# A change to a kernel

A Trainium2 kernel in raw Bass. Each change is traced through the code before it is run; then its result is given, and at the end why.

## The inputs

From the reference program:

~~~python
D_MODEL = 2048
BATCH = 1
SEQ = 512
DEPTH = 2
CHUNK = 64
HEAD_DIM = 64
D_MIX = D_MODEL
A_HEADS = (D_MIX // 2) // HEAD_DIM
A_WIDTH = A_HEADS * HEAD_DIM
A_LEFT_CHUNKS = 8
A_BAND = (A_LEFT_CHUNKS + 1) * CHUNK
MAX_REL_DIST = 128
B_HEADS = (D_MIX - A_WIDTH) // HEAD_DIM
B_WIDTH = B_HEADS * HEAD_DIM
B_KV_HEADS = max(1, B_HEADS // 8)
B_KV_WIDTH = B_KV_HEADS * HEAD_DIM
B_WINDOW = 128
B_BAND_CHUNKS = max(1, B_WINDOW // CHUNK)
B_BAND = B_BAND_CHUNKS * CHUNK
ROPE_THETA = 10000.0
EPS = 1e-6
NEG = -1e30
COL_SIZES = [A_WIDTH, A_WIDTH, A_WIDTH, A_WIDTH, B_WIDTH, B_KV_WIDTH, B_KV_WIDTH, B_WIDTH]
D_IN = sum(COL_SIZES)
SPLITS = [int(v) for v in np.cumsum(COL_SIZES)[:-1]]
kernel_name = "hybrid_chunked_relbias_swa_sink_gated"
_drawn_inputs = setup_inputs
def setup_inputs(seed: int = 0) -> dict:
    key = jax.random.key(seed)
    ks = jax.random.split(key, 8)
    x = jax.random.normal(ks[0], (BATCH, SEQ, D_MODEL), jnp.float32)
    norm_g = 1.0 + 0.02 * jax.random.normal(ks[1], (DEPTH, D_MODEL), jnp.float32)
    w_in = jax.random.normal(ks[2], (DEPTH, D_MODEL, D_IN), jnp.float32) * (D_MODEL ** -0.5)
    a_rel_bias = 0.1 * jax.random.normal(ks[3], (DEPTH, A_HEADS, 2 * MAX_REL_DIST + 1), jnp.float32)
    b_sinks = 0.5 * jax.random.normal(ks[4], (DEPTH, B_HEADS), jnp.float32)
    w_out = jax.random.normal(ks[5], (DEPTH, D_MIX, D_MODEL), jnp.float32) * (D_MIX ** -0.5)
    final_norm_g = 1.0 + 0.02 * jax.random.normal(ks[6], (D_MODEL,), jnp.float32)
    return {"x": x, "norm_g": norm_g, "w_in": w_in, "a_rel_bias": a_rel_bias,
            "b_sinks": b_sinks, "w_out": w_out, "final_norm_g": final_norm_g}
def setup_inputs(seed=0):
    import zlib
    import numpy as np
    out = dict(_drawn_inputs(seed))
    spreads = {}
    factors = {'norm_g': 8.0, 'a_rel_bias': 8.0, 'b_sinks': 8.0, 'final_norm_g': 2.79}
    for name, (base, spread) in spreads.items():
        noise = np.random.default_rng([zlib.crc32(name.encode()), seed]).standard_normal(out[name].shape)
        drawn = base * np.exp(spread * noise) if base else spread * noise
        out[name] = __import__('jax').numpy.asarray(drawn.astype(out[name].dtype))
    for name, factor in factors.items():
        out[name] = (out[name] * factor).astype(out[name].dtype)
    return out
~~~

## The kernel

This version passes the check below. Parts that the changes do not touch are left out, as marked.

~~~python
from contextlib import ExitStack
import numpy as np
import concourse.bass as bass
from concourse import mybir
F32 = mybir.dt.float32
F32R = mybir.dt.float32r
ALU = mybir.AluOpType
ACT = mybir.ActivationFunctionType
P = 128
SEQ = 512
D_MODEL = 2048
DEPTH = 2
# ... lines 13 to 24 left out
QT = SEQ // P
PAIRS = A_WIDTH // P
# ... lines 27 to 37 left out
V_LAYER = PAIRS + 1
# ... lines 39 to 43 left out
SUM_K = 5
CHUNKS = (("s", 0), ("s", 1), ("s", 2), ("s", 3), ("s", 4), ("p", 0), ("p", 1), ("p", 2))
BLOCKS = 7 * P
PLAIN = 4 * P
N_PLAIN = KT // 2 - SUM_K
SUM_PLACES = 3
SUM_TURNS = tuple(len(range(p, SUM_K, SUM_PLACES)) for p in range(SUM_PLACES))
PLAIN_FIRST = (SUM_PLACES * BLOCKS, SUM_PLACES * BLOCKS + PLAIN, SUM_PLACES * BLOCKS - PLAIN)
W11, W12, S3, W22, S1, S2, S4 = range(7)
IN_SUM_K = 4
IN_CHUNKS = (("p", 0), ("p", 1), ("s", 0), ("s", 1), ("s", 2), ("s", 3), ("p", 2), ("p", 3))
IN_PAIRS = 2 * (PAIRS - 1)
IN_PLACE = (0, 1, 2, 3, 4, 1, 2, 3)
IN_FIRST = (0, PLAIN, PLAIN + BLOCKS, PLAIN + 2 * BLOCKS, PLAIN + 3 * BLOCKS)
IN_TURNS = (1, 2, 2, 2, 1)
HI_AHEAD = 3
LO_AHEAD = 2
Y_STAGE = 6
# ... lines 62 to 70 stand in the diff
TILES_B = (("q", 2), ("q", 3), ("g", 0), ("q", 4), ("q", 5), ("g", 1), ("q", 6), ("q", 7),
           ("g", 2), ("g", 3), ("g", 4), ("g", 5), ("g", 6), ("g", 7))
POINTS_B = PTS * len(TILES_B)
Q_AT = (12, 24, 38)
GATED_AT = (16, 25, 37, 41, 45, 49, 55, 57)
N_SET = 4
WARM = 17
X_TILES = (1, 1, 2, 2, 2, 4, 4)
X_FIRST = tuple(sum(X_TILES[:c]) for c in range(len(X_TILES)))
EXT = 640
PT_STEP = 384
PT_A = 1664
Q_B = 2048
ARENA = SEQ * 2 + 2 * PT_A
N_CONST = 6
def trunk(nc, xT, w, rb, sinks, gains, cos, sin, eye, flip, ext, xs, ys, out):
    with ExitStack() as ctx:
        def sb(name, shape, dt=F32):
# ... lines 89 to 99 left out
        with nc.sbuf_tensor("xy", [P, KT, SEQ], F32) as xy:
# ... lines 101 to 108 left out
        probs = sb("probs", [P, 2, SEQ])
        temp = sb("temp", [P, 7, SEQ])
        rstd = sb("rstd", [P, SEQ])
        r_cols = sb("r_cols", [P, QT])
# ... lines 113 to 127 left out
        t_q, t_k, t_sw, t_ot, t_gate, t_graw, t_cos = (temp[:, i, :] for i in range(7))
        t_v = t_q
        res = [t_q, t_k]
        sq = [t_sw, t_ot]
        acc = [t_graw, t_gate]
        ext_sb = temp[0:2 * PAIRS * DEPTH, 0:2, :].rearrange("p a b -> p (a b)")[:, 0:EXT]
        a_v = v_st[:, 0:1024].rearrange("p (t c) -> p t c", t=QT)
        v_own = v_st[:, 0:1024].rearrange("p (g t c) -> p g t c", g=2, t=QT)
        v_shift = v_st[:, 1024:2048].rearrange("p (g t c) -> p g t c", g=2, t=QT)
# ... lines 137 to 248 left out
        def pair_a(L, a):
            return L * (2 * PAIRS) + a
# ... lines 251 to 258 left out
        def tile_b(T, kind, b):
            return T + (A_SLOTS + 4 + TILES_B.index((kind, b)))
# ... lines 261 to 272 left out
        def att_a(L, a):
            return pair_a(L, a), L * V_LAYER + a, step_a(L, a)
        def xy_tile(j):
            if isinstance(j, int):
                return xy[:, j, :]
            return xy[:, bass.ds(j, 1), :].rearrange("p o s -> p (o s)")
        def turned_views(pt, ps, e):
            i = e % QT
            first = pt[:, i * P:(i + 1) * P]
            dst = bass.AP(tensor=first.tensor, offset=first.offset,
                          ap=[list(first.ap[0]), [PT_STEP, i + 1], [1, P]])
            return dst, ps[:, 0:(i + 1) * P].rearrange("p (k c) -> p k c", c=P)
        def low_scores(n):
            out = []
            for j0, nj, keys in runs(n):
                src = ps_s2[:, j0:j0 + nj, :].rearrange("p j (r c) -> p j r c", r=2)[:, :, :, P:P + keys]
                dst = probs[:, n % 2, :].rearrange("p (j r c) -> p j r c", j=2, r=2)[:, j0:j0 + nj, :, 0:keys]
# ... lines 290 to 317 left out
        def block_of(buf, n, b):
            first = n % SUM_PLACES * BLOCKS + b * P
            return buf[:, first:first + P]
        def y_sum(part, j):
# ... lines 322 to 325 left out
            first = (2048 if i == 3 else 0) + (part * 2 + r) * SEQ
            return buf[:, first:first + SEQ]
# ... lines 328 to 331 left out
        w1, w2, u_sum = probs[:, 0, :], probs[:, 1, :], t_cos[:, 0:SEQ // 2]
        def sq_first(j):
            if j % 2:
                return sq[1] if j % 4 == 3 else probs[:, 0, :]
            return sq[0] if j % 4 == 2 else probs[:, 1, :]
        def sq_first_count(j):
            return j // 2 + 1 + (0 if j % 2 else KT // 2)
        def in_place(i):
            kind, n = IN_CHUNKS[i]
            first = IN_FIRST[IN_PLACE[i]]
            return slice(first, first + (BLOCKS if kind == "s" else PLAIN))
        def in_block(buf, i, b):
            first = IN_FIRST[IN_PLACE[i]] + b * P
            return buf[:, first:first + P]
# ... lines 346 to 373 left out
        def _(sp):
# ... lines 375 to 391 left out
            def load_residual(L, j, par):
                with sp.If(L < 1):
                    rows = xT[:, j, :] if isinstance(j, int) else xT[:, bass.ds(j, 1), :].rearrange("p o s -> p (o s)")
# ... lines 395 to 408 left out
            def load_place(l, o, i, lows):
# ... lines 410 to 412 left out
                first = place(i).start
                t, q = divmod(c if kind == "s" else SUM_K + c, PTS)
                sp.dma_start(raw_f[:, first:first + PLAIN], w[n + t][:, q * PLAIN:(q + 1) * PLAIN]
# ... lines 416 to 441 left out
            def load_in(T, L, u, j):
# ... lines 443 to 447 left out
                first = in_place(i).start
                sp.dma_start(raw_f[:, first:first + PLAIN], w_v[bass.ds((T + (j // 8 * 2 + t)) * P, P), q * PLAIN:(q + 1) * PLAIN]
                             ).then_inc(in_raw[IN_PLACE[i]], 16)
            def keep_y(L, a):
                sp.wait_ge(y_done, pair_a(L, a) + 1)
# ... lines 453 to 480 left out
            with sp.Fori(0, DEPTH) as L:
# ... lines 482 to 492 left out
                with sp.Fori(1, PAIRS - 1) as u:
# ... lines 494 to 542 left out
        def _(pe):
# ... lines 544 to 565 left out
            def wait_bank(T, s):
                pe.wait_ge(proj_free, T + (s - 1))
            def turn_v(v):
                pe.wait_ge(proj_free, v)
                for t in range(QT):
                    mm = pe.transpose(ps_o[0][:, t * P:(t + 1) * P], t_v[:, t * P:(t + 1) * P], eye_sb[:, :])
                mm.then_inc(v_turned, 1)
            def scores_a(g, v, e0, e):
                h, i = divmod(e, QT)
# ... lines 575 to 577 left out
                if e >= 1:
                    pe.wait_ge(biased, e0 + e)
# ... lines 580 to 588 left out
            def turn_a(e0, e):
                i = e % QT
                pe.wait_ge(normed, e0 + (e + 1))
                if e >= 1:
                    pe.wait_ge(pt_done, e0 + e)
                for kt in range(i + 1):
                    mm = pe.transpose(ps_t[0][:, kt * P:(kt + 1) * P], probs[:, e % 2, kt * P:(kt + 1) * P],
                                      flip_sb[:, :])
                mm.then_inc(turned, 1)
            def values_a(g, v, e0, h):
# ... lines 599 to 602 left out
                pe.wait_ge(pt_done, e0 + (h + 1) * QT)
                for kt in range(QT - 1):
                    for part in (pt_hi, pt_lo):
                        pe.matmul(ps_o[h][:, kt * P:SEQ], a_v[:, kt, h * P:(h + 1) * P],
                                  part[:, kt * (PT_STEP + P):kt * PT_STEP + SEQ],
                                  start=(kt == 0 and part is pt_hi), stop=(kt == QT - 2 and part is pt_lo))
                pe.matmul(ps_o[1 - h][:, 0:2 * P].rearrange("p (w c) -> p w c", w=2), a_v[:, QT - 1, h * P:(h + 1) * P],
                          pt_last, start=True, stop=True).then_inc(o_done, 1)
            def scores_b(L, n):
# ... lines 612 to 614 left out
                if n == 0:
                    pe.wait_ge(k_done, L * V_LAYER + V_LAYER)
# ... lines 617 to 624 left out
            def turn_b(L, n):
                pe.wait_ge(normed, step_b(L, n) + 1)
                pe.wait_ge(pt_done, step_b(L, n) - 1)
                for j, c, keys in blocks(n):
                    for r in range(2):
                        c0 = j * 256 + r * P
                        mm = pe.transpose(ps_t[n % 2][:, c0:c0 + P], probs[:, n % 2, c0:c0 + P], eye_sb[:, :])
                mm.then_inc(turned, 1)
            def values_b(L, n):
                kv = n // E_B // 2
                if n == 0:
                    pe.wait_ge(v_done, L * V_LAYER + V_LAYER)
# ... lines 637 to 642 left out
                        mm = pe.matmul(ps_o[n % 2][:, j * 256:(j + 1) * 256], v[:, kv, c // 2, :],
                                       pt_b[part][:, n % 2, j * 256:(j + 1) * 256], start=part == 0, stop=part == 1,
                                       skip_group_check=True)
                mm.then_inc(o_done, 1)
            def attend(att, p):
                g, v, e0 = att
                if p in PV_A:
                    values_a(g, v, e0, PV_A.index(p))
                if p in TURN_A:
                    turn_a(e0, TURN_A.index(p))
                if p in SCORES_A:
                    scores_a(g, v, e0, SCORES_A.index(p))
            def attend_b(L, point):
                for n in at_point(point, VALUES_AT):
                    values_b(L, n)
                for n in at_point(point, TURN_AT):
                    turn_b(L, n)
                for n in at_point(point, 0):
# ... lines 661 to 667 stand in the diff
                        if p == TURN_V_AT:
                            turn_v(T)
                        project(T, s, pt)
            def sum_products_in(L, pair, i, n):
                (c1, c2), (pa, pb) = in_banks(pair)
                (c11, c12), (c21, _) = left_right(c1), left_right(c2)
                (p1, p6), (p5, p7) = left_right(pa), left_right(pb)
                h_hi = [left_right(act_hi[:, 2 * n + r, :]) for r in range(2)]
                h_lo = [left_right(act_lo[:, 2 * n + r, :]) for r in range(2)]
                t_hi = [left_right(h_sum(0, 2 * n + r)) for r in range(2)]
                t_lo = [left_right(h_sum(1, 2 * n + r)) for r in range(2)]
                pe.wait_ge(h_sum_lo, (L * IN_SUM_K + n + 1) * 2)
                products = ((c11, W12, h_hi[1][0], h_lo[1][0]), (c12, S4, h_hi[1][1], h_lo[1][1]),
                            (c21, W22, t_hi[1][0], t_lo[1][0]), (p1, W11, h_hi[0][0], h_lo[0][0]),
                            (p5, S1, t_hi[0][0], t_lo[0][0]), (p6, S2, t_hi[1][1], t_lo[1][1]),
                            (p7, S3, t_hi[0][1], t_lo[0][1]))
                for dst, b, hi, lo in products:
                    first = n == 0 and b in (W11, S1)
                    last = n == IN_SUM_K - 1 and dst not in (c11, c12, c21)
                    wh = in_block(hi_f, i, b)
                    pe.matmul(dst, wh, hi, start=first, stop=False, skip_group_check=True)
# ... lines 689 to 691 left out
            def plain_products_in(pair, i, j):
                (c1, c2), _ = in_banks(pair)
                first = in_place(i).start
                for r, dst in enumerate((c1[:, :], c2[:, :])):
                    for k in range(2):
                        row = 2 * IN_SUM_K + 2 * j + k
                        cols = slice(first + (2 * r + k) * P, first + (2 * r + k + 1) * P)
                        last = j == KT // 2 - IN_SUM_K - 1 and k == 1
                        pe.matmul(dst, hi_f[:, cols], act_hi[:, row, :], start=j == 0 and k == 0, stop=False, skip_group_check=True)
                        pe.matmul(dst, hi_f[:, cols], act_lo[:, row, :], start=False, stop=False, skip_group_check=True)
                        mm = pe.matmul(dst, lo_f[:, cols], act_hi[:, row, :], start=False, stop=last, skip_group_check=True)
# ... lines 703 to 706 left out
            def unit_sums(T, L, u, att):
                for p in range(16):
                    attend(att, p)
                    if p == TURN_V_AT:
                        turn_v(T)
                    i = p % 8
                    kind, n = IN_CHUNKS[i]
                    q = pair_in(L, u, p)
                    if i == 0:
                        pe.wait_ge(in_summed, q * 4 + 4)
                    if i == 2:
                        pe.wait_ge(rows_added, q * 2 + (2 * L + 2))
                    pe.wait_ge(w_lo_done, T * PTS + (p + 1))
                    if kind == "s":
                        sum_products_in(L, p // 8, i, n)
                    else:
                        plain_products_in(p // 8, i, n)
# ... lines 724 to 733 left out
            def mean_square(L):
                pe.wait_ge(presum, L * 2 + 2)
                for t in range(QT):
                    mm = pe.matmul(ps_s[0][:, t:t + 1], acc[1][:, t * P:(t + 1) * P], ones_sb[:, 0:1],
                                   start=t == 0, stop=t == QT - 1, skip_group_check=True)
# ... lines 739 to 766 left out
            def sum_products(L, o, n):
# ... lines 768 to 778 left out
                for dst, b, hi, lo in products:
                    first = n == 0 and b in (W11, W12, W22, S1)
                    wh = block_of(hi_f, n, b)
                    mm = pe.matmul(dst, wh, hi, start=first, stop=False, skip_group_check=True)
# ... lines 783 to 786 left out
            def plain_products(L, o, i, j):
                (c1, c2), _ = sum_banks(o)
                first = place(i).start
                for r, dst in enumerate((c1[:, :], c2[:, :])):
                    for k in range(2):
                        row = 2 * SUM_K + 2 * j + k
                        cols = slice(first + (2 * r + k) * P, first + (2 * r + k + 1) * P)
                        mm = pe.matmul(dst, hi_f[:, cols], act_hi[:, row, :], start=False, stop=False, skip_group_check=True)
                        if o == OUT_TILES // 2 - 1 and k == 0 and r == 0:
                            mm.then_inc(rows_done, 1)
                        pe.matmul(dst, hi_f[:, cols], act_lo[:, row, :], start=False, stop=False, skip_group_check=True)
                        mm = pe.matmul(dst, lo_f[:, cols], act_hi[:, row, :], start=False, stop=j == N_PLAIN - 1 and k == 1,
# ... lines 799 to 813 left out
            def spread(L):
                pe.wait_ge(root_done, L + 1)
                for t in range(QT):
# ... lines 817 to 824 left out
            for L in range(DEPTH):
# ... lines 826 to 838 left out
                with pe.Fori(1, PAIRS) as u:
                    unit_sums(T + u * 4, L, u, att_a(L, u - 1))
                pe.wait_ge(in_summed, (L + 1) * (IN_PAIRS * 4) + 4)
                unit(T + A_SLOTS, att_a(L, PAIRS - 1))
# ... lines 843 to 870 left out
        def _(act):
# ... lines 872 to 881 left out
            def hi_v_a(v):
                act.wait_ge(v_turned, v + 1)
                copy(v_st[:, 0:1024].rearrange("p (t r c) -> p t r c", t=QT, c=64)[:, :, 0::3, :],
                     ps_o[0][:, :].rearrange("p (t r c) -> p t r c", t=QT, c=64)).then_inc(v_hi_done, 1)
            def hi_v_b(v):
                act.wait_ge(v_turned, v + 1)
                src = ps_o[0][:, :].rearrange("p (t g c) -> p g t c", t=QT, g=2)
                copy(v_own[:, :, :, 0:64], src)
                copy(v_shift[64:P, :, 1:QT, 0:64], src[0:64, :, 1:QT, :])
                copy(v_shift[0:64, :, 1:QT, 0:64], src[64:P, :, 0:QT - 1, :]).then_inc(v_hi_done, 1)
            def hi_q(src_ready, g):
                src_ready()
                for h in range(2):
                    rows = slice(64 * h, 64 * h + 64)
                    dst = q_st[rows, h, :].rearrange("p (t c) -> p t c", t=QT)
                    src = t_q[rows, :].rearrange("p (t c) -> p t c", t=QT)
# ... lines 898 to 901 left out
                for h in range(2):
                    rows = slice(64 * h, 64 * h + 64)
                    last = copy(q_b[rows, b % 2, :, h, :], t[rows, :].rearrange("p (n c) -> p n c", c=CHUNK), scale=SCALE)
                last.then_inc(q_hi_done, 1)
            def hi_k(src_ready):
                src_ready()
                for h in range(2):
                    for half in range(2):
                        last = copy(k_hi2[64 * half:64 * half + 64, h, :], t_k[64 * h:64 * h + 64, :])
                last.then_inc(k_hi_done, 1)
            def hi_p(g, e0, e):
                if e == QT:
                    act.wait_ge(o_done, g * 2 + 1)
                act.wait_ge(turned, e0 + (e + 1))
                dst, src = turned_views(pt_hi, ps_t[0], e)
                copy(dst, src).then_inc(pt_hi_done, 1)
            def hi_p_b(L, n):
                act.wait_ge(turned, step_b(L, n) + 1)
# ... lines 920 to 932 stand in the diff
                act.wait_ge(s_done, step_b(L, n) + 1)
                for dst, src in low_scores(n):
                    last = copy(dst, src)
                last.then_inc(s_low, 1)
                other()
                act.wait_ge(biased, step_b(L, n) + 1)
                for j, c, keys in blocks(n):
                    for r in range(2):
                        b = j * 2 + r
                        row = probs[:, n % 2, b * P:b * P + keys]
                        nc.scalar.activation(row, row, ACT.Exp, bias=nmax[:, n % 2, b:b + 1], scale=-1.0,
                                             accum_out=psum_e[:, n % 2, b:b + 1])
                for r in range(2):
                    last = nc.scalar.activation(sink_e[:, n % 2, r::2], nmax[:, n % 2, r::2], ACT.Exp,
                                                bias=psink_now[:, r:r + 1])
                last.then_inc(exp_done, 1)
            def half_out(g, h):
                act.wait_ge(o_done, g * 2 + (h + 1))
                copy(t_ot[64 * h:64 * h + 64, :], ps_o[h][64 - 64 * h:128 - 64 * h, :]).then_inc(o_half, 1)
            def half_out_b(L, n):
                act.wait_ge(o_done, out_b(L, n) + 1)
                for h in range(2):
                    last = copy(t_halves(n, slice(64 * h, 64 * h + 64)), out_cols(n, slice(64 - 64 * h, P - 64 * h), h))
                last.then_inc(o_half, 1)
            def gate(tile, dst):
                act.wait_ge(proj_free, tile + 1)
# ... lines 959 to 972 stand in the diff
                for n in at_point(point, TURN_AT):
                    hi_p_b(L, n)
                scores = at_point(point, 0)
                for n in scores:
                    softmax_b(L, n, other)
                if not scores:
                    other()
            def square(L, j, half, par):
                act.wait_ge(x_ready, L * KT + (j + 1))
                act.wait_ge(acc_done[par], L * (KT // 2 - par) + half)
                nc.scalar.activation(sq[par], xy_tile(j), ACT.Square).then_inc(sq_done, 1)
            def scale_h(L, half):
                if half == 0:
                    act.wait_ge(h_lo_done, L * KT + KT)
                    if L > 0:
                        act.wait_ge(x_stored, 16 * OUT_TILES)
                for k in range(IN_SUM_K * half, IN_SUM_K * half + IN_SUM_K):
                    nc.scalar.activation(xy[:, k, :], xy[:, k, :], ACT.Copy,
# ... lines 991 to 997 left out
            def hi_y_sums(L, first, last):
                for n in range(first, last):
# ... lines 1000 to 1058 left out
            def unit_sums(T, L, u, att, g):
                for p in range(16):
                    def other():
                        if isinstance(u, int) and p + HI_AHEAD >= 16:
                            hi_next(tile0(L) + A_SLOTS, L, p + HI_AHEAD - 16)
                        else:
                            hi_in(T, L, u, p + HI_AHEAD)
                    attend(att, p, other)
                    if p == TANH_AT:
                        gate(T - 2, t_gate)
                    if p == TURN_V_AT:
                        hi_v_a(att[1])
                    if p % 8 == SUM_AT:
                        copy_p1(L, u, p)
                    if p == HI_Q_AT:
                        hi_q(lambda: act.wait_ge(proj_free, T + 1), g)
                    if p == HI_K_AT:
                        hi_k(lambda: act.wait_ge(proj_free, T + 2))
            def unit(T, L, att, nxt):
                hi_next(T, L, PTS - 1)
                for s in range(4):
                    for pt in range(PTS):
                        p = s * PTS + pt
                        attend(att, p, lambda: split_w(T, s + 1, pt))
                        if p == TANH_AT:
                            gate(T - 2, t_gate)
                        if p == TURN_V_AT:
                            hi_v_a(att[1])
                        duties(T, L, p, nxt)
            def duties(T, L, p, nxt):
                kind, g = nxt
                if kind == "a_first":
                    if p == 12:
                        hi_q(lambda: act.wait_ge(proj_free, T + 1), g)
# ... lines 1093 to 1099 stand in the diff
            def phase_b(L, T, points, split):
                for point in points:
                    if point == 0:
                        hi_q_b(L, 1, t_k)
                    attend_b(L, point, lambda: split(point))
                    if point == 1:
                        hi_v_b(L * V_LAYER + PAIRS)
                    if point in Q_AT:
                        for i in range(2):
                            hi_q_b(L, Q_AT.index(point) * 2 + 2 + i, t_queries(i))
                    if point and point % PTS == 0:
                        kind, b = TILES_B[point // PTS - 1]
                        if kind == "g":
                            gate(tile_b(T, "g", b), t_gate)
            def load_table(column):
                copy(scrap[:, column:column + 1], eps_sb[:, :])
            def root(L):
                act.wait_ge(ms_done, L + 1)
                nc.scalar.activation(r_cols[:, :], ps_s[0][:, 0:QT], ACT.Sqrt, scale=1.0 / D_MODEL,
# ... lines 1119 to 1133 left out
            for L in range(DEPTH):
                T = tile0(L)
                load_table(1)
                for c in range(PTS):
# ... lines 1138 to 1143 left out
                    for k in range(c * KC, (c + 1) * KC):
                        if L < 1:
                            if k in X_FIRST:
                                act.wait_ge(x_in[X_FIRST.index(k)], 16)
                                act.sem_inc(x_ready, X_TILES[X_FIRST.index(k)])
# ... lines 1149 to 1174 left out
                for s in (2, 3):
                    for pt in range(PTS):
# ... lines 1177 to 1185 left out
                        if p in (10, 11, 14, 15):
                            hi_h_sums(L, (10, 11, 14, 15).index(p))
                        duties(T, L, p, ("a_first", pair_a(L, 0)))
                with act.Fori(1, PAIRS - 1) as u:
                    unit_sums(T + u * 4, L, u, att_a(L, u - 1), pair_a(L, u))
                unit_sums(T + (PAIRS - 1) * 4, L, PAIRS - 1, att_a(L, PAIRS - 2), pair_a(L, PAIRS - 1))
                unit(T + A_SLOTS, L, att_a(L, PAIRS - 1), ("b", None))
# ... lines 1193 to 1205 left out
                def hi_ys(first, last):
                    for k in range(first, last):
# ... lines 1208 to 1266 left out
        def _(dve):
# ... lines 1268 to 1280 left out
            def lo_q(g):
                dve.wait_ge(q_hi_done, g + 1)
                for h in range(2):
                    own, other = slice(64 * h, 64 * h + 64), slice(64 - 64 * h, 128 - 64 * h)
                    dst = q_st[other, h, :].rearrange("p (t c) -> p t c", t=QT)
                    hi = q_st[own, h, :].bitcast(F32).rearrange("p (t c) -> p t c", t=QT)
                    src = t_q[own, :].rearrange("p (t c) -> p t c", t=QT)
                    last = low(dst, src[:, :, ::-1], hi, SCALE)
                last.then_inc(q_done, 1)
            def lo_q_b(L, b, t):
                dve.wait_ge(q_hi_done, pair_b(L, b) + 1)
                for h in range(2):
                    own, other = slice(64 * h, 64 * h + 64), slice(64 - 64 * h, 128 - 64 * h)
                    last = low(q_b[other, b % 2, :, h, :], t[own, :].rearrange("p (n c) -> p n c", c=CHUNK),
# ... lines 1295 to 1303 left out
            def lo_v_a(v):
                dve.wait_ge(v_hi_done, v + 1)
                low(a_v[:, :, 64:192].rearrange("p t (r c) -> p t r c", r=2),
                    ps_o[0][:, :].rearrange("p (t r c) -> p t r c", t=QT, r=2),
                    v_st[:, 0:1024].bitcast(F32).rearrange("p (t r c) -> p t r c", t=QT, c=64)[:, :, 0::3, :]
                    ).then_inc(v_done, 1)
            def lo_v_b(v):
                dve.wait_ge(v_hi_done, v + 1)
                src = ps_o[0][:, :].rearrange("p (t g c) -> p g t c", t=QT, g=2)
                hi = v_own[:, :, :, 0:64].bitcast(F32)
                low(v_own[:, :, :, 64:P], src, hi)
                low(v_shift[64:P, :, 1:QT, 64:P], src[0:64, :, 1:QT, :], hi[0:64, :, 1:QT, :])
                low(v_shift[0:64, :, 1:QT, 64:P], src[64:P, :, 0:QT - 1, :], hi[64:P, :, 0:QT - 1, :]).then_inc(v_done, 1)
            def bias_a(v, i0, e0, e):
                v2 = i0 * 2
                n = (e % QT + 1) * P
                if e == 0:
                    dve.wait_ge(strips_in, i0 * 32 + 32)
                dve.wait_ge(s_done, e0 + (e + 1))
                carry_wait(dve)
                bias = strips[:, e // QT, SEQ - n:SEQ]
                if e % QT == 0:
                    low_part = probs[:, e % 2, P:2 * P]
                    nc.vector.tensor_tensor(low_part, ps_s[0][:, P:2 * P], bias, ALU.add).then_inc(low_biased, 1)
                    dve.wait_ge(low_biased, v2 + (e // QT + 1))
                    carry_wait(dve)
                    bias = low_part
                nc.vector.tensor_tensor_reduce(
                    out=probs[:, e % 2, 0:n], in0=ps_s[0][:, 0:n], in1=bias,
                    scale=-1.0, scalar=LOWEST, op0=ALU.add, op1=ALU.min,
                    accum_out=nmax[:, e % 2, 0:1]).then_inc(biased, 1)
            def bias_b(L, n):
# ... lines 1336 to 1339 left out
                for j, c, keys in blocks(n):
                    for r in range(2):
                        b = j * 2 + r
                        row = probs[:, n % 2, b * P:b * P + keys]
                        last = nc.vector.tensor_tensor_reduce(
                            out=row, in0=ps_s[j][:, r * 256:r * 256 + keys], in1=row, scale=-1.0,
                            scalar=nsink_now[:, r:r + 1], op0=ALU.add, op1=ALU.min, accum_out=nmax[:, n % 2, b:b + 1])
                last.then_inc(biased, 1)
            def invert(e0, e):
                dve.wait_ge(exp_done, e0 + (e + 1))
                nc.vector.reciprocal(rden[:, e % 2, 0:1], psum_e[:, e % 2, 0:1]).then_inc(rden_done, 1)
            def normalise_b(L, n):
# ... lines 1352 to 1357 left out
                for j0, nj, keys in runs(n):
                    rows = probs[:, n % 2, j0 * 256:(j0 + nj) * 256].rearrange("p (b c) -> p b c", c=P)[:, :, 0:keys]
                    first = rden[:, n % 2, j0 * 2:(j0 + nj) * 2]
                    inverse = bass.AP(tensor=first.tensor, offset=first.offset,
                                      ap=[list(first.ap[0]), [1, nj * 2], [0, keys]])
                    last = nc.vector.tensor_tensor(rows, rows, inverse, ALU.mult)
                last.then_inc(normed, 1)
            def lo_p(e0, e):
                dve.wait_ge(pt_hi_done, e0 + (e + 1))
# ... lines 1367 to 1386 left out
            def sum_halves(g, h, tile, k):
                dve.wait_ge(o_half, g * 2 + (h + 1))
                rows, other = slice(64 * h, 64 * h + 64), slice(64 - 64 * h, 128 - 64 * h)
                nc.vector.tensor_tensor(xy_rows(rows, tile), ps_o[h][rows, :], t_ot[rows, :], ALU.add).then_inc(o_join, 1)
                y = xy_rows(rows, tile)[:, SEQ - P:SEQ]
                parts = [ps_o[1 - h][half, w * P:(w + 1) * P] for half in (rows, other) for w in range(2)]
# ... lines 1393 to 1395 left out
            def xy_rows(rows, j):
                if isinstance(j, int):
                    return xy[rows, j, :]
                return xy[rows, bass.ds(j, 1), :].rearrange("p o s -> p (o s)")
            def gated(g, tile):
                dve.wait_ge(o_sum, g * 2 + 2)
                dve.wait_ge(gate_done, g + 1)
                nc.vector.tensor_tensor(xy_tile(tile), xy_tile(tile), t_gate, ALU.mult).then_inc(y_done, 1)
            def gated_b(L, b):
                dve.wait_ge(o_sum, out_b(L, b // 2 * E_B + E_B))
                dve.wait_ge(gate_done, pair_b(L, b) + 1)
                nc.vector.tensor_tensor(xy_tile(PAIRS + b), xy_tile(PAIRS + b), t_gate, ALU.mult).then_inc(y_done, 1)
            def gate(g):
                dve.wait_ge(tanh_done, g + 1)
                nc.vector.scalar_tensor_tensor(out=t_gate, in0=t_gate, scalar=1.0, in1=t_graw, op0=ALU.add,
                                               op1=ALU.mult).then_inc(gate_done, 1)
            def take_sinks(L, D):
                col = L * PAIRS + 2 * D
                nc.vector.tensor_copy(nsink_now[:, :], nsink[:, bass.ds(col, 2)]).then_inc(sink_copied, 1)
                nc.vector.tensor_copy(psink_now[:, :], psink[:, bass.ds(col, 2)]).then_inc(sink_copied, 1)
                dve.wait_ge(sink_copied, col + 2)
            def attend(att, p, L, ab, tile, other=lambda: None):
# ... lines 1418 to 1433 stand in the diff
                for n in at_point(point, VALUES_AT):
                    sum_halves_b(L, n)
                for n in at_point(point, TURN_AT):
                    lo_p_b(L, n)
                for n in at_point(point, 0):
                    bias_b(L, n)
            def duties(T, L, p, nxt):
                kind, g, v = nxt
                if kind == "a_first":
                    if p == 12:
                        dve.wait_ge(ext_out, 16)
                        take(T, 0, t_q, ps=ps_t[0])
                        take(T, 1, t_k, ps=ps_o[1])
                        take(T, 2, t_graw, 0.5, ps=ps_o[0])
                    if p == 13:
                        lo_q(g)
                    if p == 14:
                        lo_k(v)
                if kind == "b":
                    if p == 4:
# ... lines 1454 to 1460 stand in the diff
                        take(T, 2, t_k)
                    if p == 13:
                        lo_q_b(L, 0, t_q)
            def lo_in(T, j):
                dve.wait_ge(w_hi_done, T * PTS + (j + 1))
                i = j % 8
                low(lo_f[:, in_place(i)], raw_f[:, in_place(i)], hi_f[:, in_place(i)].bitcast(F32)).then_inc(w_lo_done, 1)
            def lo_next(T, c):
                dve.wait_ge(w_hi_done, T * PTS + (c + 1))
                low(w_lo[:, 0, chunk(c)], w_raw[:, 0, chunk(c)], w_hi[:, 0, chunk(c)].bitcast(F32)).then_inc(w_lo_done, 1)
            def sum_of_products_in(L, u, p):
                q = pair_in(L, u, p)
                done = q * 4 + 4
                (p1, p6), (p5, p7) = (left_right(b) for b in in_banks(p // 8)[1])
                (w1l, w1r), (w2l, w2r) = left_right(in_w1), left_right(in_w2)
                dve.wait_ge(in_copied, q + 1)
                nc.vector.tensor_tensor(w2r, p6, w1l, ALU.add).then_inc(in_summed, 1)
                dve.wait_ge(in_summed, done + 1)
                nc.vector.tensor_tensor(w2l, p7, w2r, ALU.add).then_inc(in_summed, 1)
                nc.vector.tensor_tensor(w1r, p5, w2r, ALU.add).then_inc(in_summed, 1)
                dve.wait_ge(in_summed, done + 3)
                nc.vector.tensor_tensor(w2r, p5, w2l, ALU.add).then_inc(in_summed, 1)
            def take_pair(T, L, u, pair, dsts):
                q = pair_in(L, u, pair * 8)
                dve.wait_ge(proj_done, T + (2 * pair + 3))
                dve.wait_ge(in_summed, q * 4 + 8)
                rows = list(zip(in_banks(pair)[0], (in_w1, in_w2), dsts))
                for bank_of, row, (dst, scale) in rows:
                    nc.vector.tensor_tensor(dst, bank_of[:, :], row, ALU.add).then_inc(rows_added, 1)
                for n, (bank_of, row, (dst, scale)) in enumerate(rows):
# ... lines 1491 to 1507 stand in the diff
                        gate(att[0])
                    if p % 8 == SUM_AT:
                        sum_of_products_in(L, u, p)
                    if p == 8:
                        take_pair(T, L, u, 0, ((t_q, 1.0), (t_k, 1.0)))
                    if p == LO_Q_AT:
# ... lines 1514 to 1520 stand in the diff
                    low(h_sum(1, j), xy[:, j, :], h_sum(0, j).bitcast(F32)).then_inc(h_sum_lo, 1)
            def unit(T, L, att, ab, nxt):
                for c in range(LO_AHEAD, PTS):
                    lo_next(T, c)
                for s in range(4):
# ... lines 1526 to 1531 stand in the diff
                            gate(att[0])
                        duties(T, L, p, nxt)
            def phase_b(L, T, points, split):
                B = T + (A_SLOTS + 4)
                for point in points:
                    if point == 0:
                        dve.wait_ge(q_done, pair_b(L, 1))
                        take(B, -1, t_v)
                        lo_q_b(L, 1, t_k)
                    elif point % PTS == 0 and point <= POINTS_B:
                        s = point // PTS - 1
                        kind, b = TILES_B[s]
                        if kind == "g":
                            take(B, s, t_graw, 0.5)
                        else:
                            take(B, s, t_queries(b))
                    attend_b(L, point)
                    split(point)
                    if point == 1:
                        lo_v_b(L * V_LAYER + PAIRS)
                    for i in range(2):
                        if point - i in Q_AT:
                            lo_q_b(L, Q_AT.index(point - i) * 2 + 2 + i, t_queries(i))
# ... lines 1555 to 1558 left out
                    if point in GATED_AT:
                        gated_b(L, GATED_AT.index(point))
# ... lines 1561 to 1674 left out
            def sum_odd(L, j, half, src=sq[1], count=None):
                dve.wait_ge(sq_done, L * KT + (j + 1) if count is None else count)
                if isinstance(half, int) and half == 0:
# ... lines 1678 to 1693 left out
            for L in range(DEPTH):
# ... lines 1695 to 1724 left out
                for s in (2, 3):
                    for pt in range(PTS):
# ... lines 1727 to 1733 left out
                        duties(T, L, p, ("a_first", pair_a(L, 0), L * V_LAYER))
                        if s == 2:
                            split_w(T, 3, pt)
                        elif pt > PTS - 1 - LO_AHEAD:
                            lo_in(T + 4, pt - (PTS - LO_AHEAD))
                        if p in (10, 11, 14, 15):
                            lo_h_sums(L, (10, 11, 14, 15).index(p))
                take(T, 3, t_v, ps=ps_t[1])
                dve.wait_ge(proj_free, T + 4)
                dve.sem_inc(rows_added, 2)
                dve.wait_ge(k_done, L * V_LAYER + 1)
                carry_wait(dve)
                if L < 1:
                    dve.wait_ge(const_in, 16 * N_CONST)
                    nc.vector.tensor_scalar(nsink[:, :], psink[:, :], -1.0, None, ALU.mult).then_inc(nsink_set, 1)
                    dve.wait_ge(nsink_set, 1)
                if L > 0:
                    nc.vector.memset(strips[64:P, :, SEQ - CHUNK:SEQ], NEG).then_inc(strips_set, 1)
# ... lines 1752 to 1761 stand in the diff
                    for k in range(first, last):
                        dve.wait_ge(y_hi_done, L * KT + (k + 1))
                        low(act_lo[:, k, :], xy[:, k, :], act_hi[:, k, :].bitcast(F32)).then_inc(y_lo_done, 1)
                def weights(point):
                    split_w(T + (A_SLOTS + 4), point // PTS + 1, point % PTS)
                    if point == 53:
                        lo_ys(0, 2)
                    if point == 54:
                        lo_ys(2, 4)
                    if point == 55:
                        split_w(O, 1, 0)
                def last_weights(point):
                    if point == 56:
                        lo_ys(4, 8)
                    if 57 <= point < 60:
                        split_w(O, 1, point - 56)
                        lo_ys(8 + (point - 57) * 2, 10 + (point - 57) * 2)
                    if point == 60:
# ... lines 1780 to 1818 left out
            def finish(h, ks):
                for k in ks:
                    if k >= LAST_PAIR:
                        dve.wait_ge(half_ready, h * 2 + k - LAST_PAIR + 1)
                    row = xy[:, k, tokens(h)]
                    nc.vector.scalar_tensor_tensor(out=rows_out[:, k, :] if h else row, in0=row, scalar=gain_sb[:, DEPTH * KT + k:DEPTH * KT + k + 1],
# ... lines 1825 to 1846 left out
        def _(pool):
            def sum_even(L, j, half, src=sq[0], count=None):
                pool.wait_ge(sq_done, L * KT + (j + 1) if count is None else count)
                if isinstance(half, int) and half == 0:
# ... lines 1851 to 1892 left out
            with pool.Fori(0, DEPTH) as L:
                for n in range(IN_SUM_K):
                    sum_h(L, n)
                with pool.Fori(1, PAIRS) as u:
# ... lines 1897 to 1908 left out
                with pool.Fori(1, OUT_TILES // 2 - 1) as o:
# ... lines 1910 to 1971 left out
~~~

## The check

Each version is built for the chip and then run in the instruction-level simulator with its race detector on. The run must end, and the outputs must be finite and agree with the reference within bounds. A version can fail by a data race, a semaphore race, a deadlock, NaN or inf, wrong values, a read of memory that it has not written, or a refusal by the build. The simulator fills memory that was never written with NaN and refuses most reads of bytes that still belong to an earlier tile.

## Change 1, to the kernel above

~~~diff
--- before.py
+++ after.py
@@ -62,9 +62,11 @@
 SUM_AT = 6
 SCORES_A = (0, 1, 3, 4, 6, 7, 9, 10)
 TURN_A = tuple(p + 2 for p in SCORES_A)
-PV_A = (7, 13)
+PV_A = (8, 14)
+HALF_OUT_AT = (8, 14)
+SUM_HALVES_AT = (12, 15)
 TANH_AT, TURN_V_AT, GATE_AT = 3, 4, 5
-HI_Q_AT, LO_Q_AT, HI_K_AT, LO_K_AT = 10, 11, 11, 12
+HI_Q_AT, LO_Q_AT, HI_K_AT, LO_K_AT = 10, 11, 12, 13
 SCORES_B = (2, 5, 8, 11, 15, 18, 21, 24, 28, 31, 34, 37, 41, 44, 47, 50)
 TURN_AT = 3
 VALUES_AT = 5
@@ -661,7 +663,8 @@
                     scores_b(L, n)
             def unit(T, att):
                 for s in range(4):
-                    wait_bank(T, s)
+                    if s > 1:
+                        wait_bank(T, s)
                     for pt in range(PTS):
                         p = s * PTS + pt
                         attend(att, p)
@@ -920,13 +923,13 @@
                 for keys, cols in turned_b(n):
                     last = copy(pt_b[0][0:keys, n % 2, cols], ps_t[n % 2][0:keys, cols])
                 last.then_inc(pt_hi_done, 1)
-            def softmax_a(e0, e, other):
-                n = (e % QT + 1) * P
-                row = probs[:, e % 2, 0:n]
+            def exp_a(e0, e):
+                row = probs[:, e % 2, 0:(e % QT + 1) * P]
                 act.wait_ge(biased, e0 + (e + 1))
                 nc.scalar.activation(row, row, ACT.Exp, bias=nmax[:, e % 2, 0:1], scale=-1.0,
                                      accum_out=psum_e[:, e % 2, 0:1]).then_inc(exp_done, 1)
-                other()
+            def normalise_a(e0, e):
+                row = probs[:, e % 2, 0:(e % QT + 1) * P]
                 act.wait_ge(rden_done, e0 + (e + 1))
                 copy(row, row, scale=rden[:, e % 2, 0:1]).then_inc(normed, 1)
             def softmax_b(L, n, other):
@@ -959,14 +962,15 @@
                 nc.scalar.activation(dst, t_graw, ACT.Tanh).then_inc(tanh_done, 1)
             def attend(att, p, other=lambda: None):
                 g, v, e0 = att
+                if p - 1 in SCORES_A:
+                    normalise_a(e0, SCORES_A.index(p - 1))
                 if p in TURN_A:
                     hi_p(g, e0, TURN_A.index(p))
-                if p in PV_A:
-                    half_out(g, PV_A.index(p))
                 if p in SCORES_A:
-                    softmax_a(e0, SCORES_A.index(p), other)
-                else:
-                    other()
+                    exp_a(e0, SCORES_A.index(p))
+                other()
+                if p in HALF_OUT_AT:
+                    half_out(g, HALF_OUT_AT.index(p))
             def attend_b(L, point, other=lambda: None):
                 for n in at_point(point, VALUES_AT):
                     half_out_b(L, n)
@@ -1093,7 +1097,7 @@
                     if p == 13:
                         hi_k(lambda: act.wait_ge(proj_free, T + 2))
                 if kind == "b":
-                    if p == HI_K_AT:
+                    if p == 11:
                         hi_k(lambda: act.wait_ge(rope_done, L * ROPES + 1))
                     if p == 12:
                         hi_q_b(L, 0, t_q)
@@ -1418,16 +1422,16 @@
                 g, v, e0 = att
                 if p in SCORES_A:
                     bias_a(v, L * PAIRS + ab, e0, SCORES_A.index(p))
+                other()
                 if p in TURN_A:
                     lo_p(e0, TURN_A.index(p))
-                if p in PV_A:
-                    h = PV_A.index(p)
+                if p in SCORES_A:
+                    invert(e0, SCORES_A.index(p))
+                if p in SUM_HALVES_AT:
+                    h = SUM_HALVES_AT.index(p)
                     sum_halves(g, h, tile, (L * PAIRS + ab) * 2)
                     if h == 1:
                         gated(g, tile)
-                other()
-                if p in SCORES_A:
-                    invert(e0, SCORES_A.index(p))
             def attend_b(L, point):
                 for n in at_point(point, 1):
                     normalise_b(L, n)
@@ -1454,7 +1458,7 @@
                         take(T, 0, t_k)
                     if p == 8:
                         take(T, 1, t_q)
-                    if p == LO_K_AT:
+                    if p == 12:
                         lo_k(L * V_LAYER + PAIRS)
                     if p == 12:
                         dve.wait_ge(k_done, L * V_LAYER + V_LAYER)
@@ -1491,17 +1495,19 @@
                     dve.wait_ge(rows_added, q * 2 + (2 * L + n + 3))
                     nc.vector.scalar_tensor_tensor(out=dst, in0=dst, scalar=scale, in1=rstd[:, :], op0=ALU.mult, op1=ALU.mult
                                                    ).then_inc(proj_free, 1)
-            def unit_sums(T, L, u, att, ab, g, v):
+            def unit_sums(T, L, u, att, ab, g, v, first=False, last=False):
                 for p in range(16):
                     def other():
-                        if isinstance(u, int) and p + LO_AHEAD >= 16:
+                        if last and p + LO_AHEAD >= 16:
                             lo_next(tile0(L) + A_SLOTS, p + LO_AHEAD - 16)
                         else:
                             lo_in(T, p + LO_AHEAD)
-                    if p == PV_A[0]:
+                    if p == SUM_HALVES_AT[0]:
                         dve.wait_ge(y_kept, L * (16 * (PAIRS - 2)) + u * 16)
                         carry_wait(dve)
                     attend(att, p, L, ab, Y_STAGE, other)
+                    if p == 0 and not first:
+                        take_pair(T - 4, L, u - 1, 1, ((t_graw, 0.5), (t_v, 1.0)))
                     if p == TURN_V_AT:
                         lo_v_a(att[1])
                     if p == GATE_AT:
@@ -1514,7 +1520,6 @@
                         lo_q(g)
                     if p == LO_K_AT:
                         lo_k(v)
-                take_pair(T, L, u, 1, ((t_graw, 0.5), (t_v, 1.0)))
             def lo_h_sums(L, n):
                 for j in (2 * n, 2 * n + 1):
                     dve.wait_ge(h_sum_hi, L * (2 * IN_SUM_K) + (j + 1))
@@ -1526,6 +1531,8 @@
                     for pt in range(PTS):
                         p = s * PTS + pt
                         attend(att, p, L, ab, ab, lambda: split_w(T, s + 1, pt))
+                        if p == 0:
+                            take_pair(T - 4, L, PAIRS - 1, 1, ((t_graw, 0.5), (t_v, 1.0)))
                         if p == TURN_V_AT:
                             lo_v_a(att[1])
                         if p == GATE_AT:
@@ -1752,10 +1759,11 @@
                     dve.wait_ge(strips_set, 1)
                     dve.wait_ge(x_stored, 16 * OUT_TILES)
                     carry_wait(dve)
-                with dve.Fori(1, PAIRS - 1) as u:
+                unit_sums(T + 4, L, 1, att_a(L, 0), 0, pair_a(L, 1), L * V_LAYER + 1, first=True)
+                with dve.Fori(2, PAIRS - 1) as u:
                     unit_sums(T + u * 4, L, u, att_a(L, u - 1), u - 1, pair_a(L, u), L * V_LAYER + u)
                 u = PAIRS - 1
-                unit_sums(T + u * 4, L, u, att_a(L, u - 1), u - 1, pair_a(L, u), L * V_LAYER + u)
+                unit_sums(T + u * 4, L, u, att_a(L, u - 1), u - 1, pair_a(L, u), L * V_LAYER + u, last=True)
                 unit(T + A_SLOTS, L, att_a(L, PAIRS - 1), PAIRS - 1, ("b", None, None))
                 O = T + IN_TILES
                 def lo_ys(first, last):
~~~

### Trace

1. The diff, in order.
 - Constants: `PV_A` (7,13) becomes (8,14). `HALF_OUT_AT` (8,14) and `SUM_HALVES_AT` (12,15) are new. `HI_K_AT`/`LO_K_AT` become 12/13.
 - PE `unit`: `wait_bank` only for s = 2, 3 (semaphore `proj_free`).
 - ACT: `softmax_a` splits into `exp_a` and `normalise_a` (`probs`, `psum_e`, `rden`, `normed`). `attend` is reordered, and `half_out` (`ps_o`, `t_ot`, `o_half`) comes last.
 - ACT and DVE duties "b": literals 11 and 12 replace the moved constants.
 - DVE `attend`: `other()` moves before `lo_p`, and `sum_halves` comes last.
 - DVE `unit_sums`/`unit`: `take_pair` of pair 1 moves from the end of a unit to p = 0 of the next one (`t_graw`, `t_v`, `rows_added`, `proj_free`). The `y_kept` wait moves from p = 7 to 12. Flags `first` and `last` are new, and u = 1 is peeled.

2. Does the softmax split close? SCORES_A is 0,1,3,4,6,7,9,10; TURN_A is 2,3,5,6,8,9,11,12.
 - p = 0: DVE `bias_a(0)`, `lo_in(2)`, `invert(0)`; ACT `exp_a(0)`, `hi_in(3)`.
 - p = 1: ACT `normalise_a(0)` waits `rden_done` e0+1, met by `invert(0)`, then `exp_a(1)`.
 - p = 2: ACT `normalise_a(1)`, then `hi_p(0)` on `turned` e0+1. PE `turn_a(0)` at p = 2 needs `normed` e0+1, already given.
 - p = 3: PE `turn_a(1)` needs `normed` e0+2 (ACT p = 2) and `pt_done` e0+1 (DVE p = 2).
 The last score, e = 7 at p = 10, is normalised at p = 11 and turned at 12. Every step e has one normalise, since p-1 reaches 11 < 16.

3. Are the two-deep buffers overwritten early? `bias_a(2)` writes `probs[:, 0]` at p = 3 after `s_done` e0+3. PE issues `turn_a(0)` at p = 2 before `scores_a(2)`, and the Trainium skill's TensorE page states that matmuls complete in program order. `rden[:, 0]` is rewritten by `invert(2)`, after `exp_done` e0+3; ACT's `normalise_a(0)` precedes that exp, and its `normed` was already needed by turn 0. `psum_e[:, 0]` was read before `rden_done`, which ACT waited on. Closed.

4. Does moving `other()` starve or cross anything? DVE at p waits `w_hi_done` for chunk p+2, made by ACT at p-1, where HI_AHEAD is 3. At p = 15 chunk 17 comes from ACT p = 14. ACT's `hi_in(p+3)` replaces the place of chunk p-1 (IN_PLACE repeats at distance 4); PE can finish p-1 without ACT's point p. `lo_in` has no PE wait of its own, so it leans on the hidden wait in `hi_in`, as far as the printed lines show. No cycle appears among the three engines.

5. Values and halves. PE p = 8: `values_a(0)` needs `pt_done` e0+4, given by `lo_p(3)` at DVE p = 6. It is before `turn_a(4)`, so ACT `hi_p(4)`'s wait on `o_done` g*2+1 is met. ACT then does `half_out(0)`. DVE sums at p = 12, and PE `values_a(1)` at 14 needs `pt_done` e0+8 from `lo_p(7)` at p = 12, given before `sum_halves(0)`. ACT `half_out(1)` at 14, DVE sum at 15. `ps_o` therefore lives longer. The next writer is `turn_v` at PE p = 4 of the next unit, which waits `proj_free` T. That tick now comes from `take_pair` at DVE p = 0, behind `gated`, whose `o_sum` wait of g*2+2 covers both halves. The `o_sum` wait inside `values_a` is presumably in left-out lines.

6. Does the late `take_pair` block PE? In `unit_sums` PE at i = 0 waits `in_summed` only, made at DVE p = 14. At i = 2 of pair 0 it waits `rows_added` q*2+2L+2, reached by DVE p = 0. To reach that, DVE needs `s_done` from PE p = 0 and exp from ACT p = 0; neither needs `rows_added`. `turn_v` at p = 4 and ACT `gate(T-2)` at p = 3 follow it. No cycle.

7. In `unit`, the old `wait_bank(T,0)` asks `proj_free` T-1 before PE's `scores_a(0)`, while DVE takes only after `bias_a(0)`. That would have been a cycle, so the removal is needed. Is it safe? Only if `project(T,0)` and `(T,1)` do not use pair 1's c banks. The first pair waits `rows_added` 2L+2 only at i = 2, where its p banks start, and that count is seeded after `take(T, 3, t_v, ps=ps_t[1])`; so `ps_t[1]` fits pair 0's p banks. The waits at i = 0 and i = 2 fit c and p banks swapping between pairs: pair 1's c banks are then pair 0's p banks, and pair 1's p banks are the projection banks. The printed wait `in_summed` (L+1)*56+4 equals q*4+8 for q = 14L+13, so those are read out. The bank table itself is left out; the counts agree with it. s = 2 waits T+1 (`take` at p = 4) and s = 3 waits T+2 (p = 8): both reachable.

8. Destinations. `t_v` is `t_q`: at p = 0 it replaces the query read by `hi_q` at 10 and `lo_q` at 11 of the unit before; `lo_q` waits `q_hi_done`. It is read by `turn_v` at 4, and `take_pair` 0 at p = 8 follows `lo_v_a`, which waits through `v_hi_done` to `v_turned`. `t_graw` is read at 3 and 5. `t_gate` is rewritten by tanh at p = 3 after `proj_free` T-1, behind `gated` of p = 15. `in_w1`/`in_w2` are rewritten from p = 6; ACT has by then waited `biased` for a step after p = 0.

9. `hi_k` at 12 and `lo_k` at 13 use `t_k` from p = 8, and the next scores are at p = 0. `hi_q` at 10 follows `exp_a(7)`, so all eight scores have read `q_st`. In `unit`, literals 11 and 12 keep the old points; `take(T, 2, t_k)` at 12 stays after `lo_k`.

10. Peeling: u = 1 is an int now, so the old `isinstance` test on DVE would mistake it for the last unit; `last` replaces it. ACT keeps its loop from 1 and its test. Arguments for u = 1 are ab = 0 and v = L*V_LAYER+1, as the loop formula gives. `first=True` skips the take whose tiles were taken by `take(T, 2..3)`. Takes for u = 1..6 come at u+1, and u = 7 in `unit` with T-4 = tile0+28 (if A_SLOTS is 32). Seven takes, none twice.

11. SP: `keep_y` waits `y_done`, now given at p = 15 after `lo_in(17)`, where before it came after `lo_in(14)`. Could SP hold chunk 16 or 17 behind `keep_y`? That would hang. The order in SP's loop is left out. Raw place 0 is free for chunk 16 after `lo_in(8)`, and place 1 for chunk 17 after `lo_in(13)` at p = 11, so a prefetching order has both loaded before; this remains open. The `y_kept` wait at p = 12 is looser than at 7 and still precedes the first write of `Y_STAGE`.

12. Weighing: every printed chain closes. No operand form is new and no buffer grows. The riskiest access is PE's unguarded projection in `unit` at s = 0 and 1, closed by the `in_summed` wait ahead of it; the open place is SP's `keep_y` order, which would hang. A pass is forecast.

Verdict before the run: it passes the check (chance of passing: 75 in 100).

### Result

The version passed the check. It also gave the right result on a Trainium2 chip.

## Why change 1 passed

A near version deadlocked:

~~~text
DeadlockException: Deadlock detected!
simulate(): machine quiescent with 8 timeline(s) still parked — deadlock:
  Core 0: DVE waits for PE, PE waits for DVE.
  The program has branches, so an instruction said to be still to come may never run.
  Core 0: DVE is stuck at I-10884 (EventSemaphore, just before kernel.py:1330): s_done (Sem176) is 56 and must be >= 57. PE I-1940 (Matmult, kernel.py:587) would add 1, but comes 1 instruction after I-1939, where PE is stuck; 55 more instructions would add to it.
[cut]
~~~

From that version to this one:

~~~diff
--- before.py
+++ after.py
@@ -664,5 +664,6 @@
             def unit(T, att):
                 for s in range(4):
-                    wait_bank(T, s)
+                    if s > 1:
+                        wait_bank(T, s)
                     for pt in range(PTS):
                         p = s * PTS + pt
@@ -1097,5 +1098,5 @@
                         hi_k(lambda: act.wait_ge(proj_free, T + 2))
                 if kind == "b":
-                    if p == HI_K_AT:
+                    if p == 11:
                         hi_k(lambda: act.wait_ge(rope_done, L * ROPES + 1))
                     if p == 12:
@@ -1458,5 +1459,5 @@
                     if p == 8:
                         take(T, 1, t_q)
-                    if p == LO_K_AT:
+                    if p == 12:
                         lo_k(L * V_LAYER + PAIRS)
                     if p == 12:
~~~

The easiest place to break was PE's `unit`. `take_pair(T - 4, L, PAIRS - 1, 1, ...)` now runs on DVE at p = 0, after `attend`, hence after `bias_a(0)`. So when PE enters `unit`, the last two `proj_free` ticks, up to T, have not been given. `wait_bank(T, 0)` asks for T - 1 before `scores_a(0)`. DVE cannot give it until `bias_a(0)` has its `s_done`, which only that score raises.

The near version shows this cycle. DVE parks at `s_done` 56 of 57 (seven pairs of eight scores done), and PE I-1940, which would add the tick, is one instruction behind the stuck I-1939, likely `wait_bank(T, 0)`. `if s > 1:` removes it. The rule comes from the code and the message: a wait must not precede the instruction on which its own producer depends.

Before the change, `take_pair` closed the previous unit, so the wait was harmless. What still guards the projections: `in_summed` before `unit`, and `turn_v(T)`, which waits `proj_free` T before `project(T, 1, 0)`. The bank of `project(T, 0)` is in left-out lines.

The literals 11 and 12 keep `lo_k` ahead of the `k_done` wait at p = 12. With `LO_K_AT` = 13 DVE would wait for its own later `lo_k`, likely a second hang, not run.

The trace in hindsight. The forecast was right. Step 7 decided it: it found the near version's cycle. False steps:
- Step 2, "p-1 reaches 11": the last normalise is at p = 11, where p-1 is 10; the conclusion stands.
- Step 4, "`IN_PLACE` repeats at distance 4": places 0 and 4 repeat at 8.
- Step 6, "waits `in_summed` only": PE also waits `w_lo_done`, and for i = 0 at p = 8 the `in_summed` count comes from DVE p = 6, not 14.
- Step 7, "first pair waits `rows_added` 2L+2": the trace gives q = 14L+13 for the last of 14 pairs, so the first has q = 14L and its own formula gives 30L+2; 2L+2 holds only for L = 0.
- Step 12, "unguarded projection in `unit` at s = 0 and 1": at s = 1 `turn_v(T)` waits `proj_free` T first. Step 7's condition on `(T,1)` is needless for the same reason.

Step 4's place reuse, step 5's `o_sum` wait in `values_a`, step 7's banks and step 11's SP order rested on left-out lines. The pass settles step 11's doubt about a hang in the simulator.

To carry over. When a consumer's release is moved behind the next unit's first dependent step, check every wait at the head of that unit on the producing engine for a count only the moved release gives, and check points that shared a retimed constant.
